# Two-layer gated trunk with dilated and forgetting attention in split float32r

A Trainium2 kernel in Tile, and a series of changes to it. Each change is traced through the code, then its result is given.

Each layer projects eight head pairs, runs four dilated and four forgetting-attention pairs, applies a gate, an output projection and a second gated projection. Operands are split into a high and a low `F32R` part, and `mm3` issues three matmuls per product. The class `Weights` streams weights through three `raw` buffers and five `whi`/`wlo` slots; `ready` allows a conversion into a reused slot only when the slot's earlier owner is in `freed`. The pair loop overlaps the projection of pair `p` with scores, transposes and value products of earlier pairs, using PSUM pools of two, two and four banks. Data dependencies and slot releases order the engines, `InOrder` keeps TensorE in program order, and `behind` adds issue-order edges on ScalarE and VectorE.

## The inputs

The reference program's inputs, by name, type and shape:

~~~text
x: float32 [1, 512, 1024]
p: float32 [2, 1, 512, 256]
positions: int32 [1, 512]
norm_g: float32 [2, 1024]
w_in: float32 [2, 1024, 4104]
b_f: float32 [2, 8]
qk_norm_g: float32 [2, 4, 64]
w_out: float32 [2, 1024, 1024]
w_ple: float32 [2, 256, 1024]
ple_norm_g: float32 [2, 1024]
w_ple_gate: float32 [2, 1024, 1024]
~~~

## The kernel

This version passes the check below.

~~~python
import math
from contextlib import ExitStack
import numpy as np
import concourse.bass as bass
import concourse.tile as tile
from concourse import mybir
F32 = mybir.dt.float32
F32R = mybir.dt.float32r
I32 = mybir.dt.int32
AF = mybir.ActivationFunctionType
ALU = mybir.AluOpType
AX = mybir.AxisListType
PSUM = bass.MemoryType.PSUM
P = 128
S = 512
D = 1024
DEPTH = 2
NK = D // P
NT = S // P
NPAIR = 8
NDIL = 4
HD = 64
EPS = 1e-6
BIG = 1e30
QW = 384
QW0 = 392
SLOT = 3 * QW0
NSLOT = 5
NRAW = 3
WARM = 9
PZ = 2
ON_POOL = ()
C2S, C3A, C3B, CG = 5, 1, 7, 5
LATE = 0
PA, PB, PC = 0, 1, 2
HALF_PI = float(np.float32(math.pi / 2))
PI_SAFE = 3.1415925
def two_pi_parts():
    parts, rest = [], 2.0 * math.pi
    for _ in range(5):
        e = math.floor(math.log2(rest))
        q = 2.0 ** (e - 4)
        c = math.floor(rest / q) * q
        parts.append(c)
        rest -= c
    parts.append(float(np.float32(rest)))
    return parts
def constants():
    i = np.arange(P)[:, None]
    j = np.arange(P)[None, :]
    ident = (i == j).astype(np.float32)
    causal = np.where(j <= i, 0.0, BIG)
    blocks = []
    for b in (3, 2, 1, 0):
        dist = b * P + i - j
        c = (dist <= 128).astype(int) + (dist % 4 == 0) + (dist % 16 == 0)
        c = np.where(dist >= 0, c, 0)
        blocks.append(np.where(c > 0, -np.log(np.maximum(c, 1)), BIG))
    md = np.concatenate(blocks, axis=1)
    return np.ascontiguousarray(
        np.concatenate([ident, causal, md], axis=1).astype(np.float32))
NCST = 2 * P + S
INV_FREQ = (1.0, 0.1939227432012558, 0.03760603070259094, 0.007292664609849453,
            0.0014142135623842478, 0.00027424818836152554, 5.3182957344688475e-05,
            1.0313385246263351e-05)
class InOrder:
    def __init__(self, tc, eng):
        self.tc, self.eng = tc, eng
    def matmul(self, *a, **k):
        return self.tc.keep_in_program_order(self.eng.matmul(*a, **k))
    def transpose(self, *a, **k):
        return self.tc.keep_in_program_order(self.eng.transpose(*a, **k))
class Weights:
    def __init__(self, nc, wp, rp, specs):
        self.nc, self.wp, self.rp, self.specs = nc, wp, rp, specs
        self.n_dma = self.n_conv = 0
        self.raw = {}
        self.tiles = {}
        self.own = {}
        self.at = (0, 0)
        self.by_slice = 0
        self.slots = []
        self.freed = set()
    def load(self):
        i = self.n_dma
        if i >= len(self.specs) or i - self.n_conv >= NRAW:
            return False
        name, src = self.specs[i]
        n = src.shape[1] * src.shape[2]
        r = self.rp.tile([P, SLOT], F32, tag="raw", name="raw")
        self.nc.sync.dma_start(r[:, :n].rearrange("p (a b) -> p a b", a=src.shape[1]), src)
        self.raw[i] = (r, n)
        self.n_dma += 1
        return True
    def slice_load(self):
        i, k = self.at
        name, src = self.specs[i]
        m = src.shape[2]
        if k == 0:
            n = src.shape[1] * m
            self.raw[i] = (self.rp.tile([P, SLOT], F32, tag="raw", name="raw"), n)
            self.n_dma = i + 1
        self.nc.sync.dma_start(self.raw[i][0][:, k * m:(k + 1) * m], src[:, k, :])
        self.at = (i, k + 1) if k + 1 < src.shape[1] else (i + 1, 0)
    def slice_conv(self):
        i, k = self.n_conv, self.by_slice
        name, src = self.specs[i]
        a, m = src.shape[1:]
        n = a * m
        if k == 0:
            self.cur = self.slot(name, a, n)
        hi, lo = self.cur
        sl = slice(k * m, (k + 1) * m)
        self.split(hi[:, sl], lo[:, sl], self.raw[i][0][:, sl])
        self.by_slice += 1
        if self.by_slice == a:
            self.raw.pop(i)
            self.n_conv, self.by_slice = i + 1, 0
    def slot(self, name, a, n):
        hi = self.wp.tile([P, SLOT], F32R, tag="whi", name="whi")
        lo = self.wp.tile([P, SLOT], F32R, tag="wlo", name="wlo")
        self.tiles[name] = (hi[:, :n].rearrange("p (a b) -> p a b", a=a),
                            lo[:, :n].rearrange("p (a b) -> p a b", a=a))
        self.slots.append(name)
        return hi, lo
    def split(self, hi, lo, r):
        eng = self.nc.gpsimd if self.n_conv in ON_POOL else self.nc.vector
        if self.n_conv == 0 and self.by_slice == 0:
            self.first = self.nc.vector.tensor_copy(hi, r)
        else:
            self.nc.scalar.activation(hi, r, AF.Copy)
        self.lo = eng.tensor_tensor(lo, r, hi.bitcast(F32), op=ALU.subtract)
    def ready(self):
        if self.n_conv >= len(self.specs):
            return False
        if self.specs[self.n_conv][0] in self.own:
            return True
        i = len(self.slots) - NSLOT
        return i < 0 or self.slots[i] in self.freed
    def pump(self, count=1):
        for _ in range(count):
            if not self.ready():
                return
            self.conv()
    def conv(self):
        nc = self.nc
        i = self.n_conv
        while self.n_dma <= i:
            self.load()
        name, src = self.specs[i]
        r, n = self.raw.pop(i)
        a = src.shape[1]
        if name in self.own:
            for k, (hi, lo) in enumerate(zip(*self.own[name])):
                self.split(hi, lo, r[:, k * n // a:(k + 1) * n // a])
        else:
            hi, lo = self.slot(name, a, n)
            self.split(hi[:, :n], lo[:, :n], r[:, :n])
        self.n_conv += 1
        while self.load():
            pass
    def get(self, name):
        while name not in self.tiles:
            assert self.ready(), name
            self.conv()
        return self.tiles[name]
    def done(self, name):
        self.freed.add(name)
def trunk(tc, ap):
    nc = tc.nc
    V, A, G, T = nc.vector, nc.scalar, nc.gpsimd, InOrder(tc, nc.tensor)
    ctx = ExitStack()
    with ctx:
        cp = ctx.enter_context(tc.tile_pool(name="cp", bufs=1))
        wp = ctx.enter_context(tc.tile_pool(name="wp", bufs=NSLOT))
        rp = ctx.enter_context(tc.tile_pool(name="rp", bufs=NRAW))
        zp = ctx.enter_context(tc.tile_pool(name="zp", bufs=5))
        tp = ctx.enter_context(tc.tile_pool(name="tp", bufs=2))
        sp = ctx.enter_context(tc.tile_pool(name="sp", bufs=4))
        psA = ctx.enter_context(tc.tile_pool(name="psA", bufs=2, space=PSUM))
        psM = ctx.enter_context(tc.tile_pool(name="psM", bufs=2, space=PSUM))
        psS = ctx.enter_context(tc.tile_pool(name="psS", bufs=4, space=PSUM))
        dp = ctx.enter_context(tc.tile_pool(name="dp", bufs=1, space=bass.MemoryType.DRAM))
        def ptile(pool, tag):
            return pool.tile([P, S], F32, tag=tag, name=tag)
        def pair(pool, tag):
            return [ptile(pool, tag) for _ in range(2)]
        specs = []
        for l in range(DEPTH):
            for p in range(NPAIR):
                src = ap["wq0"][l] if p == 0 else ap["wq"][l, p - 1]
                for s, (k0, k1) in enumerate(((0, 3), (3, 6), (6, 8))):
                    specs.append((("q", l, p, s), src[:, k0:k1, :]))
                specs.append((("g", l, p), ap["wg"][l, p]))
            for d in range(NK):
                specs.append((("o", l, d), ap["wo"][l, d]))
            specs.append((("pt", l), ap["pT"][l]))
            for d in range(NK):
                if d % 4 == 0:
                    specs.append((("p", l, d // 4), ap["wple"][l, d // 4]))
                specs.append((("pg", l, d), ap["wpg"][l, d]))
        W = Weights(nc, wp, rp, specs)
        X = [cp.tile([P, NK, S], F32R, name=f"X{i}") for i in range(2)]
        Y = [cp.tile([P, NK, S], F32R, name=f"Y{i}") for i in range(2)]
        U = [cp.tile([P, S], F32, name=f"U{i}") for i in range(NK)]
        cst = cp.tile([P, NCST], F32, name="cst")
        ident = cst[:, 0:P]
        causal = cst[:, P:2 * P]
        mask_dil = cst[:, 2 * P:]
        tri = cp.tile([P, 4 * P], F32R, name="tri")
        lf = cp.tile([P, NT, 40], F32R, name="lf")
        invf = cp.tile([P, 8], F32, name="invf")
        gn = cp.tile([P, DEPTH, NK], F32, name="gn")
        gp = cp.tile([P, DEPTH, NK], F32, name="gp")
        gq = cp.tile([P, DEPTH, 4], F32, name="gq")
        gr = cp.tile([P, DEPTH, 2, 16], F32, name="gr")
        bf = cp.tile([P, DEPTH, 8], F32, name="bf")
        posi = cp.tile([P, NT], I32, name="posi")
        cosT = cp.tile([P, NT, 8], F32, name="cosT")
        sinT = cp.tile([P, NT, 8], F32, name="sinT")
        nsinT = cp.tile([P, NT, 8], F32, name="nsinT")
        Cg = cp.tile([P, NT, 4, 16], F32, name="Cg")
        Sg = cp.tile([P, NT, 4, 16], F32, name="Sg")
        mhalf = cp.tile([P, 1], F32, name="mhalf")
        ones1 = cp.tile([P, 1], F32, name="ones1")
        acc = cp.tile([P, S], F32, name="acc")
        Rh = cp.tile([P, S], F32, name="Rh")
        V2 = [cp.tile([P, NT, 2, P], F32R, name=f"V2{i}") for i in range(2)]
        QQ = [cp.tile([P, S], F32R, name=f"QQ{i}") for i in range(2)]
        KK = [cp.tile([P, S], F32R, name=f"KK{i}") for i in range(2)]
        MF = cp.tile([P, 20, P], F32, name="MF")
        PT = [cp.tile([P, 13, P], F32R, name=f"PT{i}") for i in range(2)]
        for l in range(DEPTH):
            W.own[("pt", l)] = (QQ, KK)
        fx = cp.tile([P, NT, 8], F32, name="fx")
        hs = dp.tile([NK, P, S], F32, name="hs")
        cd = dp.tile([8, S], F32, name="cd")
        ang = cp.tile([P, NT, 8], F32, name="ang")
        quarter = cp.tile([P, 1], F32, name="quarter")
        def rope_angles():
            pf = sp.tile([P, NT], F32, tag="pf", name="pf", bufs=1)
            G.tensor_copy(pf, posi)
            G.tensor_tensor(ang, pf[:, :, None].to_broadcast([P, NT, 8]),
                            invf[:, None, :].to_broadcast([P, NT, 8]), op=ALU.mult)
            magic = 1.5 * 2.0 ** 23
            two_pi = float(np.float32(2.0 * math.pi))
            kk, pr = sinT, cosT
            for parts in (two_pi_parts(), (two_pi, 2.0 * math.pi - two_pi)):
                G.tensor_scalar(kk, ang, 1.0 / (2.0 * math.pi), magic, op0=ALU.mult, op1=ALU.add)
                G.tensor_scalar(kk, kk, magic, 1.0, op0=ALU.subtract, op1=ALU.mult)
                for c in parts:
                    G.tensor_scalar(pr, kk, c, 1.0, op0=ALU.mult, op1=ALU.mult)
                    G.tensor_tensor(ang, ang, pr, op=ALU.subtract)
            G.tensor_scalar(ang, ang, PI_SAFE, -PI_SAFE, op0=ALU.min, op1=ALU.max)
            G.memset(quarter, HALF_PI)
        xs = ap["xT"]
        warm = QQ[0]
        V.memset(warm[:, :P].bitcast(F32), 0.0)
        V.memset(ones1, 0.0)
        wps = ptile(psM, "psM")
        A.activation(mhalf, ones1, AF.Exp)
        for i in range(WARM):
            T.matmul(wps, warm[:, :P], warm[:, None, :P].to_broadcast([P, NT, P]), start=True,
                     stop=True)
        A.dma_start(gn, ap["gn"])
        A.dma_start(posi, ap["pos"])
        for d in range(NK):
            nc.sync.dma_start(U[d], xs[d])
            if d < 6:
                W.slice_load()
        for i, v in enumerate(INV_FREQ):
            G.memset(invf[:, i:i + 1], v)
        rope_angles()
        V.memset(mhalf, -0.5)
        V.memset(ones1, 1.0)
        G.memset(tri[:, P:].bitcast(F32), 1.0)
        G.memset(lf.bitcast(F32), 0.0)
        def small_loads():
            for dst, name in ((cst, "cst"), (gp, "gp"), (gq, "gq")):
                nc.sync.dma_start(dst, ap[name])
            for l in range(DEPTH):
                a = ap["qkg"]
                nc.sync.dma_start(gr[:, l], bass.AP(tensor=a.tensor, offset=a.offset + (l * 4 + 2) * HD,
                                              ap=[[0, P], [HD, 2], [1, 16]]))
                a = ap["bf"]
                nc.sync.dma_start(bf[:, l], bass.AP(tensor=a.tensor, offset=a.offset + l * 8,
                                              ap=[[0, P], [1, 8]]))
        def scale_columns():
            V.scalar_tensor_tensor(tri[:, 0:P], causal, 1.0, ident, op0=ALU.min,
                                   op1=ALU.add)
            for l in range(DEPTH):
                for kind in (2, 3):
                    for b in (0, 64):
                        G.memset(gq[b:b + 16, l, kind:kind + 1], 1.0)
                for kind in (0, 2):
                    G.tensor_scalar(gq[:, l, kind:kind + 1], gq[:, l, kind:kind + 1], -0.125, 1.0,
                                    op0=ALU.mult, op1=ALU.mult)
        def rope_base(after):
            with tc.issue_after(after.ins):
                A.activation(sinT, ang, AF.Sin)
                A.activation(cosT, ang, AF.Abs)
                A.activation(cosT, cosT, AF.Sin, scale=-1.0, bias=quarter)
            V.tensor_scalar(nsinT, sinT, -1.0, None, op0=ALU.mult)
        def rope_tables(l):
            for kind in range(2):
                for half in range(2):
                    def out(tab):
                        return tab[:, :, kind * 2:kind * 2 + 2, half * 8:half * 8 + 8]
                    def b(t8):
                        return t8[:, :, None, :].to_broadcast([P, NT, 2, 8])
                    def g(h):
                        return gr[:, l, kind, h * 8:h * 8 + 8][:, None, None, :].to_broadcast(
                            [P, NT, 2, 8])
                    V.tensor_tensor(out(Cg), b(cosT), g(half), op=ALU.mult)
                    V.tensor_tensor(out(Sg), b(nsinT if half == 0 else sinT), g(1 - half),
                                    op=ALU.mult)
        last = {}
        def behind(*engines):
            st = ExitStack()
            for e in engines:
                st.enter_context(tc.issue_after(last[e].ins))
            return st
        def square_acc(h, d, E=V):
            if d == 0:
                A.activation(acc, h, AF.Square)
            else:
                sq = tp.tile([P, S], F32, tag="sqh", name="sqh")
                done = A.activation(sq, h, AF.Square)
                E.tensor_tensor(acc, acc, sq, op=ALU.add)
                return done
        def split_gh(dst, h, g, d):
            hi, lo = dst
            A.activation(hi[:, d], h, AF.Copy, scale=g)
            V.scalar_tensor_tensor(lo[:, d], h, g, hi[:, d].bitcast(F32), op0=ALU.mult,
                                   op1=ALU.subtract)
        def finish_stats(pool, tag):
            ps = ptile(pool, tag)
            for t in range(NT):
                T.matmul(ps[:, t:t + 1], acc[:, t * P:(t + 1) * P], ones1, start=True, stop=True)
            m = sp.tile([P, NT], F32, tag="m", name="m")
            r = sp.tile([P, NT], F32, tag="r", name="r")
            E = sp.tile([P, NT], F32, tag="E", name="E")
            rh = sp.tile([P, NT], F32, tag="rh", name="rh")
            V.tensor_scalar(m, ps[:, :NT], 1.0 / D, EPS, op0=ALU.mult, op1=ALU.add)
            G.tensor_tensor(r, m, mhalf.to_broadcast([P, NT]), op=ALU.pow)
            V.tensor_scalar(E, m, EPS, None, op0=ALU.mult)
            V.tensor_scalar(rh, r, 0.5, None, op0=ALU.mult)
            return r, E, rh
        def replicate(rh, pool, tag):
            ps = ptile(pool, tag)
            for t in range(NT):
                T.transpose(ps[:, t * P:(t + 1) * P], rh[:, t:t + 1].to_broadcast([P, P]), ident)
            A.activation(Rh, ps, AF.Copy)
        def mm3(out, lh, ll, rh_, rl, first, last):
            T.matmul(out, lh, rh_, start=first, stop=False)
            T.matmul(out, lh, rl, start=False, stop=False)
            T.matmul(out, ll, rh_, start=False, stop=last)
        def proj(l, p, t, u, ps, k0, k1):
            w = QW0 if p == 0 else QW
            for k in range(k0, k1):
                s, kk = min(k // 3, 2), k - 3 * min(k // 3, 2)
                wh, wl = W.get(("q", l, p, s))
                tk = slice(t * P, (t + 1) * P)
                mm3(ps[:, :w], u[0][:, k, tk], u[1][:, k, tk], wh[:, kk, :], wl[:, kk, :],
                    k == 0, k == NK - 1)
                if t == NT - 1 and k in (2, 5, 7):
                    W.done(("q", l, p, s))
        def evac_proj_a(l, p, t, ps, st):
            if p == 0:
                sq = U[t][:, :2 * P].rearrange("p (h d) -> p h d", h=4)
            else:
                sq = tp.tile([P, 4, HD], F32, tag="sq", name="sq", bufs=1)
            A.activation(sq, ps[:, :2 * P].rearrange("p (h d) -> p h d", h=4), AF.Square)
            ms = sp.tile([P, 4], F32, tag="ms", name="ms")
            V.tensor_reduce(ms, sq, axis=AX.X, op=ALU.add)
            V.tensor_scalar(ms, ms, 1.0 / HD, st["E"][:, t:t + 1], op0=ALU.mult, op1=ALU.add)
            f = sp.tile([P, 4], F32, tag="f", name="f")
            G.tensor_tensor(f, ms, mhalf.to_broadcast([P, 4]), op=ALU.pow)
            if p == 0:
                V.scalar_tensor_tensor(fx[:, t], ps[:, QW:QW0], st["r"][:, t:t + 1], bf[:, l],
                                       op0=ALU.mult, op1=ALU.add)
            v2 = V2[p % 2]
            vps = ps[:, 2 * P:QW].rearrange("p (h d) -> p h d", h=2)
            last["A"] = A.activation(v2[:, t, :, 0:HD], vps, AF.Copy, scale=st["r"][:, t:t + 1])
            V.scalar_tensor_tensor(v2[:, t, :, HD:P], vps, st["r"][:, t:t + 1],
                                   v2[:, t, :, 0:HD].bitcast(F32), op0=ALU.mult, op1=ALU.subtract)
            return f
        def evac_proj_b(l, p, t, ps, f):
            z = zp.tile([P, 4, HD], F32, tag="z", name="z")
            last["V"] = V.tensor_tensor(z, ps[:, :2 * P].rearrange("p (h d) -> p h d", h=4),
                                        f[:, :, None].to_broadcast([P, 4, HD]), op=ALU.mult)
            if p < NDIL:
                E = V if t == NT - 1 or p == 0 else G
                tm = sp.tile([P, 4, 16], F32, tag="tm", name="tm", bufs=1)
                E.tensor_tensor(tm[:, :, 0:8], z[:, :, 8:16], Sg[:, t, :, 0:8], op=ALU.mult)
                E.tensor_tensor(tm[:, :, 8:16], z[:, :, 0:8], Sg[:, t, :, 8:16], op=ALU.mult)
                E.tensor_tensor(z[:, :, 0:16], z[:, :, 0:16], Cg[:, t], op=ALU.mult)
                done = E.tensor_tensor(z[:, :, 0:16], z[:, :, 0:16], tm, op=ALU.add)
                if E is V:
                    last["V"] = done
            return z
        def gate_mm(l, p, u, ps, k0, k1):
            wh, wl = W.get(("g", l, p))
            for k in range(k0, k1):
                mm3(ps, wh[:, k, :], wl[:, k, :], u[0][:, k], u[1][:, k], k == 0, k == NK - 1)
            if k1 == NK:
                W.done(("g", l, p))
        def gate_evac(p, ps):
            gt = U[5 + p % 2]
            th = tp.tile([P, S], F32, tag="sqh", name="sqh")
            last["V"] = V.tensor_tensor(gt, ps, Rh, op=ALU.mult)
            return (lambda: A.activation(th, gt, AF.Tanh)), lambda: V.scalar_tensor_tensor(gt, th, 1.0, gt, op0=ALU.add, op1=ALU.mult)
        def log_forget(l):
            t = [sp.tile([P, NT, 8], F32, tag=f"lf{i}", name=f"lf{i}", bufs=1) for i in range(4)]
            y, w, lw, e = t
            V.tensor_scalar(y, fx, -1.0, None, op0=ALU.mult)
            V.tensor_tensor(y, y, fx, op=ALU.max)
            A.activation(y, y, AF.Exp, scale=-1.0)
            V.tensor_scalar(w, y, 1.0, None, op0=ALU.add)
            A.activation(lw, w, AF.Ln)
            V.tensor_scalar(e, w, 1.0, None, op0=ALU.subtract)
            V.tensor_tensor(e, y, e, op=ALU.subtract)
            V.reciprocal(w, w)
            V.tensor_tensor(e, e, w, op=ALU.mult)
            V.tensor_tensor(lw, lw, e, op=ALU.add)
            V.scalar_tensor_tensor(fx, fx, 0.0, lw, op0=ALU.min, op1=ALU.subtract)
        def cumulate():
            ps = ptile(psM, "psM")
            A.activation(lf[:, :, 0:8], fx, AF.Copy)
            V.tensor_tensor(lf[:, :, 32:40], fx, lf[:, :, 0:8].bitcast(F32), op=ALU.subtract)
            for t in range(NT):
                n = (NT - t) * P
                T.matmul(ps[0:40, S - n:], lf[:, t], tri[:, :n], start=(t == 0),
                         stop=(t == NT - 1))
            c = tp.tile([8, S], F32, tag="ob", name="c")
            A.activation(c, ps[32:40], AF.Copy)
            V.tensor_tensor(c, ps[0:8], c, op=ALU.add)
            nc.sync.dma_start(cd, c)
        HALF = (slice(0, 64), slice(64, P))
        def fox_mask(j, qt):
            x0 = 7 + 3 * qt if j == 0 else 12 - 4 * qt
            return MF[:, x0:x0 + qt + 1].rearrange("p a b -> p (a b)")
        def bias_rows(a):
            for qt in range(NT):
                for j in range(2):
                    h = 2 * (a - NDIL) + j
                    n = (qt + 1) * P
                    nc.sync.dma_start(fox_mask(j, qt), cd[h:h + 1, :n].to_broadcast([P, n]))
        def bias_causal():
            for x in (MF[:, 7:20:4], MF[:, 3:13:3]):
                V.tensor_tensor(x, x, causal[:, None, :].to_broadcast([P, NT, P]), op=ALU.add)
        def flip(dst, src):
            for h in range(2):
                T.transpose(dst[h], src[HALF[h]], ident[HALF[h], HALF[h]])
        def att_z(z):
            ps = pair(psM, "psM")
            for t in range(NT):
                for c in (0, 2):
                    o = (c // 2 * NT + t) * 64
                    flip([x[:, o:o + 64] for x in ps],
                         z[t][:, c:c + 2].rearrange("p h d -> p (h d)"))
            return ps
        def att_qk(l, a, ps):
            kinds = (2, 3) if a < NDIL else (0, 1)
            g = gq[:, l, kinds[0]:kinds[0] + 1]
            hi, lo = (x.rearrange("p (t h c) -> p h t c", h=2, t=NT) for x in QQ)
            for h in range(2):
                src = ps[h][:, :256].rearrange("p (t c) -> p t c", t=NT)
                A.activation(hi[:, h], src, AF.Copy, scale=g)
                V.scalar_tensor_tensor(lo[:, h], src, g, hi[:, h].bitcast(F32), op0=ALU.mult,
                                       op1=ALU.subtract)
            g = gq[:, l, kinds[1]:kinds[1] + 1]
            hi, lo = (x.rearrange("p (h c) -> p h c", h=2) for x in KK)
            for h in range(2):
                src = ps[h][:, 256:]
                A.activation(hi[:, h], src, AF.Copy, scale=g)
                V.scalar_tensor_tensor(lo[:, h], src, g, hi[:, h].bitcast(F32), op0=ALU.mult,
                                       op1=ALU.subtract)
        def keys(x, j, nt):
            return x.rearrange("p (h t c) -> p t h c", h=2, t=NT)[HALF[j], :nt]
        def pseg(j, qt):
            if qt == 3:
                return U[3 * j][:, :]
            if qt == 2:
                return U[3 * j + 1][:, :384]
            if qt == 1:
                return U[2][:, 256 * j:256 * j + 256]
            return U[3 * j + 1][:, 384:512]
        def att_s(a):
            fox = a >= NDIL
            b3, b2, pm = pair(psS, "psS"), pair(psS, "psS"), pair(psM, "psM")
            tiles = {}
            for qt in (3, 2, 1, 0):
                n = (qt + 1) * P
                for j in range(2):
                    tiles[(j, qt)] = (pm[j][:, 256:384], pm[j][:, :256], b2[j][:, :384], b3[j])[qt]
                for i, (x, y) in enumerate(((0, 0), (0, 1), (1, 0))):
                    for j in range(2):
                        T.matmul(tiles[(j, qt)], QQ[x][HALF[j], qt * P:(qt + 1) * P],
                                 keys(KK[y], j, qt + 1), start=i == 0, stop=i == 2)
            for qt in (3, 2, 1, 0):
                n = (qt + 1) * P
                for j in range(2):
                    seg = pseg(j, qt)
                    mx = sp.tile([P, 1], F32, tag="mx", name="mx", bufs=8)
                    sm = sp.tile([P, 1], F32, tag="sm", name="sm", bufs=8)
                    mask = fox_mask(j, qt) if fox else mask_dil[:, S - n:]
                    V.tensor_tensor_reduce(seg, tiles[(j, qt)][:, :n], mask, 1.0, 3e38,
                                           ALU.add, ALU.min, mx)
                    A.activation(seg, seg, AF.Exp, bias=mx, scale=-1.0, accum_out=sm)
                    V.reciprocal(sm, sm)
                    G.tensor_scalar(seg, seg, sm, 1.0, op0=ALU.mult, op1=ALU.mult)
        KOFF = (1, 5, 8, 10)
        def att_blocks():
            return [[pseg(j, qt)[:, kt * P:(kt + 1) * P] for kt in range(NT)
                     for qt in range(kt, NT)] for j in range(2)]
        def att_tp(banks):
            for j, blocks in enumerate(att_blocks()):
                for i in range(8):
                    flip([x[:, i * 64:i * 64 + 64] for x in banks[j]], blocks[i])
        def att_tp2(b0):
            for j, blocks in enumerate(att_blocks()):
                for i in range(2):
                    T.transpose(b0[:, (2 * j + i) * P:(2 * j + i + 1) * P], blocks[i + 8], ident)
        def halve(hi, lo, src):
            last["A"] = A.activation(hi, src, AF.Copy)
            last["V"] = V.tensor_tensor(lo, src, hi.bitcast(F32), op=ALU.subtract)
        def att_pt2(b0, j=None, pt=PT):
            jj = range(2) if j is None else range(j, j + 1)
            for x0, x1 in ((jj[0], jj[-1] + 1),):
                src = b0[:, 2 * P * x0:2 * P * x1].rearrange("p (a b) -> p a b", b=P)
                halve(*[x[:, 9 + 2 * x0:9 + 2 * x1] for x in pt], src)
        def att_pt(j, banks, pt=PT):
            for h in range(2):
                halve(*[x[:, 1:9, HALF[h]] for x in pt],
                      banks[j][h].rearrange("p (a c) -> p a c", a=8))
        def att_pv(a, j, pt=PT, pool=psS, tag="psS"):
            ps = ptile(pool, tag)
            v2 = V2[a % 2]
            for i in range(2):
                for kt in range(NT):
                    if kt < 2:
                        rhs = pt[i][:, KOFF[kt]:KOFF[kt] + NT - kt]
                    elif kt == 2:
                        rhs = pt[i][:, 8:10 + 2 * j:1 + 2 * j]
                    else:
                        rhs = pt[i][:, 10 + 2 * j]
                    T.matmul(ps[:, kt * P:], v2[:, kt, j], rhs, start=(kt == 0 and i == 0),
                             stop=(kt == NT - 1 and i == 1))
            b = slice(64 * j, 64 * j + 64)
            tm = tp.tile([HD, S], F32, tag="ob", name="ob")
            last["A"] = A.activation(tm, ps[64:128], AF.Copy)
            last["V"] = V.tensor_tensor(U[7][b], ps[0:64], tm, op=ALU.add)
        def att_o(a, dst):
            V.tensor_tensor(U[7], U[7], U[5 + a % 2], op=ALU.mult)
            A.activation(dst[0][:, a], U[7], AF.Copy)
            V.tensor_tensor(dst[1][:, a], U[7], dst[0][:, a].bitcast(F32), op=ALU.subtract)
        gh, oo = X, Y
        stats0 = None
        def four():
            return pair(psA, "psA") + pair(psM, "psM")
        first = four()
        for d in range(NK):
            if d == 0:
                W.slice_conv()
                with tc.issue_after(W.first.ins):
                    split_gh(gh, U[d], gn[:, 0, d:d + 1], d)
            else:
                split_gh(gh, U[d], gn[:, 0, d:d + 1], d)
                W.slice_conv()
            if d == 2:
                W.slice_load()
                W.slice_load()
                small_loads()
            tail = square_acc(U[d], d)
            if d == NK - 1:
                while W.load():
                    pass
                W.pump(PZ)
                stats0 = finish_stats(psS, "psS")
                rope_base(tail)
                rope_tables(0)
            if d == 0:
                wh, wl = (x[:, :QW0] for x in W.cur)
                for i in range(3):
                    for t in range(NT):
                        T.matmul(first[t][:, :QW0], gh[i % 2][:, 0, t * P:(t + 1) * P],
                                 wl if i == 2 else wh, start=i == 0, stop=False)
            for t in range(NT if d > 0 else 0):
                proj(0, 0, t, gh, first[t], d, d + 1)
        for l in range(DEPTH):
            u = gh
            st = {}
            zs = {}
            cur = {}
            def pj(p, t, k0=0, k1=NK):
                if k0 == 0:
                    cur[t] = ptile(psA, "psA")
                proj(l, p, t, u, cur[t], k0, k1)
            def ev(p, t):
                f = evac_proj_a(l, p, t, cur[t], st)
                zs[(p, t)] = evac_proj_b(l, p, t, cur[t], f)
            dps = {}
            def part(d, k0, k1, ps=None):
                if k0 == 0:
                    dps[d] = ptile(psA, "psA") if ps is None else ps
                wh, wl = W.get(("o", l, d))
                for k in range(k0, k1):
                    mm3(dps[d], wh[:, k, :], wl[:, k, :], oo[0][:, k], oo[1][:, k], k == 0,
                        k == NK - 1)
                if k1 == NK:
                    W.done(("o", l, d))
            def zt(p):
                return [zs[(p, t)] for t in range(NT)]
            if l > 0:
                first = four()
                for t in (2, 3, 0, 1):
                    proj(l, 0, t, u, first[t], 0, NK - 1)
                stats0 = finish_stats(psS, "psS")
                for t in range(NT):
                    proj(l, 0, t, u, first[t], NK - 1, NK)
            st["r"], st["E"], rh = stats0
            W.pump(PA)
            W.pump(PB)
            fs = {}
            for t in range(NT + 1):
                if t < NT:
                    cur[t] = first[t]
                    fs[t] = evac_proj_a(l, 0, t, cur[t], st)
                if t > 0:
                    zs[(0, t - 1)] = evac_proj_b(l, 0, t - 1, cur[t - 1], fs[t - 1])
                if t == 1:
                    W.pump(PC)
            gps = ptile(psS, "psS")
            gate_mm(l, 0, u, gps, 0, NK)
            replicate(rh, psS, "psS")
            if l == 0:
                scale_columns()
            for f in gate_evac(0, gps):
                f()
            for p in range(1, NPAIR):
                a, b = p - 1, p - 2
                if p == 2:
                    log_forget(l)
                if p == 7 and l + 1 < DEPTH:
                    rope_tables(l + 1)
                if p == 1:
                    pj(p, 0)
                    pj(p, 1)
                    ev(p, 0)
                    att_qk(l, 0, att_z(zt(0)))
                    W.pump(2)
                else:
                    pj(p, 0, 0, 6)
                    att_pv(b, 0)
                    att_pt(1, tps)
                    pj(p, 0, 6, NK)
                    pj(p, 1, 0, 3)
                    att_pv(b, 1)
                    pj(p, 1, 3, NK)
                    ev(p, 0)
                    with behind("A", "V"):
                        W.pump()
                    att_o(b, oo)
                ev(p, 1)
                if p > 1:
                    with behind("A", "V"):
                        W.pump()
                if a >= NDIL:
                    with behind("V"):
                        bias_causal()
                pj(p, 2)
                ev(p, 2)
                att_s(a)
                if NDIL <= p < NPAIR and a >= NDIL:
                    bias_rows(p)
                pj(p, 3)
                ev(p, 3)
                if p == NDIL:
                    cumulate()
                    bias_rows(p)
                gps = ptile(psA, "psA")
                gate_mm(l, p, u, gps, 0, NK)
                with behind("A", "V"):
                    W.pump()
                tps = [pair(psS, "psS") for _ in range(2)]
                att_tp(tps)
                pqk = att_z(zt(p))
                tpb = ptile(psA, "psA")
                att_tp2(tpb)
                tanh, rest = gate_evac(p, gps)
                att_pt(0, tps)
                with behind("A"):
                    tanh()
                att_pt2(tpb)
                with behind("A", "V"):
                    W.pump()
                last["V"] = W.lo
                att_qk(l, p, pqk)
                with behind("V"):
                    rest()
            a, b = NPAIR - 1, NPAIR - 2
            part(0, 0, 5)
            att_pv(b, 0)
            att_pt(1, tps)
            with behind("A", "V"):
                W.pump()
            part(0, 5, 6)
            part(1, 0, 3)
            att_pv(b, 1)
            with behind("A", "V"):
                W.pump()
            part(1, 3, 5)
            att_o(b, oo)
            with behind("V"):
                bias_causal()
            att_s(a)
            PT1 = [x.rearrange("p k s -> p (k s)")[:, :13 * P].rearrange("p (a b) -> p a b", a=13)
                   for x in u]
            part(1, 5, 6)
            W.pump()
            part(0, 6, 7)
            part(1, 6, 7)
            part(2, 0, 5, ptile(psS, "psS"))
            W.pump()
            tps = [pair(psM, "psM"), pair(psS, "psS")]
            tpb = ptile(psS, "psS")
            att_tp(tps)
            att_tp2(tpb)
            part(2, 5, 7)
            att_pt(0, tps)
            att_pt2(tpb, 0)
            att_pt(1, tps, PT1)
            att_pt2(tpb, 1, PT1)
            att_pv(a, 0, PT, psM, "psM")
            att_pv(a, 1, PT1)
            W.pump()
            part(3, 0, 7, ptile(psS, "psS"))
            att_o(a, oo)
            src = xs if l == 0 else hs
            for d in range(NK):
                nc.sync.dma_start(U[d], src[d])
            pg = X if gh is X else Y
            for d in range(NK):
                part(d, 7 if d < 4 else 0, NK, ptile(psS, "psS") if d > 5 else None)
                V.tensor_tensor(U[d], U[d], dps[d], op=ALU.add)
                split_gh(pg, U[d], gp[:, l, d:d + 1], d)
                square_acc(U[d], d)
                W.pump()
            nxt = Y if gh is X else X
            gps = {}
            pps = {}
            def pgate(d, k0, k1, c=slice(0, S)):
                if d not in gps or c.start > 0:
                    gps[d] = ptile(psA, "psA")
                wh, wl = W.get(("pg", l, d))
                for k in range(k0, k1):
                    mm3(gps[d][:, c], wh[:, k, :], wl[:, k, :], pg[0][:, k, c], pg[1][:, k, c],
                        k == 0, k == NK - 1)
                if k1 == NK and c.stop == S:
                    W.done(("pg", l, d))
            def gated_a(d, c):
                th = tp.tile([P, S], F32, tag="sqh", name="sqh")
                last["V"] = V.tensor_tensor(th[:, c], gps[d][:, c], Rh[:, c], op=ALU.mult)
                A.activation(th[:, c], th[:, c], AF.Tanh)
                return th
            def gated_b(d, c, th):
                V.scalar_tensor_tensor(th[:, c], th[:, c], 1.0, pps[d][:, c], op0=ALU.add,
                                       op1=ALU.mult)
                V.scalar_tensor_tensor(U[d][:, c], th[:, c], 0.5, U[d][:, c], op0=ALU.mult,
                                       op1=ALU.add)
            def gated(d, c):
                gated_b(d, c, gated_a(d, c))
            def ple(d, n=slice(0, S)):
                pps[d] = ptile(psS, "psS")
                wh, wl = W.get(("p", l, d // 4))
                for k in range(2):
                    c = slice((d % 4) * P, (d % 4 + 1) * P)
                    mm3(pps[d][:, n], wh[:, k, c], wl[:, k, c], QQ[k][:, n], KK[k][:, n], k == 0,
                        k == 1)
                if d % 4 == 3 and n.stop == S:
                    W.done(("p", l, d // 4))
            for d in range(NK):
                if d == 0:
                    ple(0)
                    pgate(0, 0, NK - 1)
                    ple(1)
                    pgate(1, 0, NK - 1)
                    pgate(0, NK - 1, NK)
                    _, _, rh = finish_stats(psM, "psM")
                    pgate(1, NK - 1, NK)
                    ple(2)
                    replicate(rh, psM, "psM")
                    ple(3)
                elif d > 1:
                    end = l == DEPTH - 1 and d == NK - 1
                    if d > 3 and not end:
                        ple(d)
                    if not end:
                        pgate(d, 0, NK)
                if l < DEPTH - 1:
                    gated(d, slice(0, S))
                    nc.sync.dma_start(hs[d], U[d])
                    split_gh(nxt, U[d], gn[:, l + 1, d:d + 1], d)
                    square_acc(U[d], d)
                elif d < NK - 1:
                    gated(d, slice(0, S))
                    nc.sync.dma_start(ap["out"][d], U[d])
                else:
                    halves = (slice(0, 256), slice(256, S))
                    ths = []
                    for c in halves:
                        pgate(d, 0, NK, c)
                        ths.append(gated_a(d, c))
                    for c, th in zip(halves, ths):
                        ple(d, c)
                        gated_b(d, c, th)
                        nc.sync.dma_start(ap["out"][d][:, c], U[d][:, c])
                with behind("V"):
                    W.pump()
            gh, oo = nxt, pg
def layout(inputs):
    f = {k: np.asarray(v) for k, v in inputs.items()}
    c = np.ascontiguousarray
    w = f["w_in"].reshape(DEPTH, NK, P, -1)
    w = w.transpose(0, 2, 1, 3)
    offs = {"q": (0, 2056), "k": (512, 2568), "v": (1024, 3080), "g": (1536, 3592)}
    def cols(kind, p):
        o = offs[kind][1] + p * P if p < NDIL else offs[kind][0] + (p - NDIL) * P
        return w[..., o:o + P]
    wq = [np.concatenate([cols("q", p), cols("k", p), cols("v", p)], axis=-1) for p in range(NPAIR)]
    wq0 = np.concatenate([wq[0], w[..., 2048:2056]], axis=-1)
    def tiles(a):
        L, K, N = a.shape
        return c(a.reshape(L, K // P, P, N // P, P).transpose(0, 3, 2, 1, 4))
    g = f["qk_norm_g"]
    return {
        "xT": c(f["x"].reshape(S, D).T.reshape(NK, P, S)),
        "pT": c(f["p"].reshape(DEPTH, S, 2, P).transpose(0, 3, 2, 1)),
        "pos": c(f["positions"].reshape(NT, P).T),
        "gn": c(f["norm_g"].reshape(DEPTH, NK, P).transpose(2, 0, 1)),
        "gp": c(f["ple_norm_g"].reshape(DEPTH, NK, P).transpose(2, 0, 1)),
        "gq": c(np.concatenate([g, g], axis=-1).transpose(2, 0, 1)),
        "qkg": c(g),
        "bf": c(f["b_f"]),
        "wq0": c(wq0),
        "wq": c(np.stack(wq[1:], axis=1)),
        "wg": c(np.stack([cols("g", p) for p in range(NPAIR)], axis=1)),
        "wo": tiles(np.concatenate([f["w_out"][:, 512:], f["w_out"][:, :512]], axis=1)),
        "wpg": tiles(f["w_ple_gate"]),
        "wple": c(f["w_ple"].reshape(DEPTH, 2, P, 2, 512).transpose(0, 3, 2, 1, 4)),
        "cst": constants(),
    }
def kernel(**inputs):
    import concourse.bacc as _bacc
    import concourse.tile as _tile
    from concourse import mybir as _mybir
    from concourse.bass_utils import run_bass_kernel_spmd as _run
    nc = _bacc.Bacc("TRN2", target_bir_lowering=False, num_devices=1)
    arrays, ap = {}, {}
    for name, a in layout(inputs).items():
        arrays[f"in_{name}_dram"] = a
        ap[name] = nc.dram_tensor(f"in_{name}_dram", a.shape, _mybir.dt.from_np(a.dtype),
                                  kind="ExternalInput").ap()
    ap["out"] = nc.dram_tensor("out_0_dram", (NK, P, S), F32, kind="ExternalOutput").ap()
    with _tile.TileContext(nc) as tc:
        trunk(tc, ap)
    r = _run(nc, [arrays], core_ids=[0])
    got = r.results[0]["out_0_dram"]
    return np.ascontiguousarray(got.reshape(D, S).T).reshape(1, S, D)
~~~

## The check

Each version is built for the chip and then run in the instruction-level simulator with its race detector on. The run must end, and the outputs must be finite and agree with the reference within bounds. A version can fail by a data race (a PSUM bank conflict among them), a semaphore race, a deadlock, NaN or inf, wrong values, a read of memory that it has not written, or a refusal by the build. The simulator fills memory that was never written with NaN and refuses most reads of bytes that still belong to an earlier tile. Tile gives a tile its slot at its first write; tiles of one tag take their slots in the order in which the code first writes them, while other ready work may be reordered; a deadlock over slots is found when the kernel is built.

## Change 1, to the kernel above

~~~diff
--- before.py
+++ after.py
@@ -703,13 +703,11 @@
             part(0, 0, 5)
             att_pv(b, 0)
             att_pt(1, tps)
-            with behind("A", "V"):
-                W.pump()
+            W.pump()
             part(0, 5, 6)
             part(1, 0, 3)
             att_pv(b, 1)
-            with behind("A", "V"):
-                W.pump()
+            W.pump()
             part(1, 3, 5)
             att_o(b, oo)
             with behind("V"):
@@ -717,6 +715,8 @@
             att_s(a)
             PT1 = [x.rearrange("p k s -> p (k s)")[:, :13 * P].rearrange("p (a b) -> p a b", a=13)
                    for x in u]
+            for x in PT1:
+                G.memset(x[:, 0].bitcast(F32), 0.0)
             part(1, 5, 6)
             W.pump()
             part(0, 6, 7)
~~~

The change drops the `behind("A", "V")` ordering from two `W.pump()` calls after the pair loop and has GpSimd zero block 0 of both `PT1` views. Two things are to be checked: whether the last projection and gate reads of the `u` columns under `PT1[:, 0]` come before the memset, and whether the unordered conversions still obtain their `whi`, `wlo` and `raw` slots without a deadlock.

`u` is the pair of `gh` tiles, [P, 8, 512] each, so block 0 of a `PT1` view is `u[i][:, 0, 0:128]`. Its last projection read is in `pj(p, 0, 0, 6)` at `p == 7`, and its last gate read is in `gate_mm(l, p, u, gps, 0, NK)` at `p == 7`. Both stand before `G.memset(x[:, 0].bitcast(F32), 0.0)` and touch the same tile, so the memset waits for them. Later `att_pv(a, 1, PT1)` takes blocks 1–4, 5–7, 8 with 11, and 12, and `split_gh(pg, ...)` at `d == 0` rewrites the columns. The zeros reach no result.

Within a layer, 35 weight tiles have taken slots when the pair loop ends: 32 for `q` and `g`, then `o` 0 to 2. The two pumps convert `("o", l, 3)` and `("o", l, 4)`. `ready` tests entries 30 and 31, `("q", l, 7, 2)` and `("g", l, 7)`, whose last matmuls precede `part(0, 0, 5)` on TensorE and need neither conversion. The `raw` load for spec `i + 3` waits for the two `split` reads of spec `i`. No circle closes.

Verdict: it passes the check.

Result: the version passed the check.

## Change 2, to the kernel above

~~~diff
--- before.py
+++ after.py
@@ -549,8 +549,8 @@
                              stop=(kt == NT - 1 and i == 1))
             b = slice(64 * j, 64 * j + 64)
             tm = tp.tile([HD, S], F32, tag="ob", name="ob")
-            last["A"] = A.activation(tm, ps[64:128], AF.Copy)
-            last["V"] = V.tensor_tensor(U[7][b], ps[0:64], tm, op=ALU.add)
+            A.activation(tm, ps[64:128], AF.Copy)
+            V.tensor_tensor(U[7][b], ps[0:64], tm, op=ALU.add)
         def att_o(a, dst):
             V.tensor_tensor(U[7], U[7], U[5 + a % 2], op=ALU.mult)
             A.activation(dst[0][:, a], U[7], AF.Copy)
@@ -561,13 +561,8 @@
             return pair(psA, "psA") + pair(psM, "psM")
         first = four()
         for d in range(NK):
-            if d == 0:
-                W.slice_conv()
-                with tc.issue_after(W.first.ins):
-                    split_gh(gh, U[d], gn[:, 0, d:d + 1], d)
-            else:
-                split_gh(gh, U[d], gn[:, 0, d:d + 1], d)
-                W.slice_conv()
+            split_gh(gh, U[d], gn[:, 0, d:d + 1], d)
+            W.slice_conv()
             if d == 2:
                 W.slice_load()
                 W.slice_load()
@@ -580,13 +575,7 @@
                 stats0 = finish_stats(psS, "psS")
                 rope_base(tail)
                 rope_tables(0)
-            if d == 0:
-                wh, wl = (x[:, :QW0] for x in W.cur)
-                for i in range(3):
-                    for t in range(NT):
-                        T.matmul(first[t][:, :QW0], gh[i % 2][:, 0, t * P:(t + 1) * P],
-                                 wl if i == 2 else wh, start=i == 0, stop=False)
-            for t in range(NT if d > 0 else 0):
+            for t in range(NT):
                 proj(0, 0, t, gh, first[t], d, d + 1)
         for l in range(DEPTH):
             u = gh
~~~

The change stops `att_pv` recording its instructions in `last`, and in the first normalisation loop handles `d == 0` like every other `d`, with `split_gh` before `slice_conv` and all matmuls through `proj`. Two things are to be checked: whether each later `behind` finds entries in `last` that create no cycle, and whether `proj` at `d == 0` reads only converted slices and starts each `first` bank once.

Inside the pair loop, `att_pv(b, 0)` and `att_pv(b, 1)` are followed by `ev(p, 0)`, which stores new `last["A"]` and `last["V"]` before the next `behind("A", "V")`. After the loop, the pump following `att_pv(b, 1)` and the `behind("V")` around `bias_causal()` find the `halve` instructions that `att_pt(1, tps)` recorded. The earliest `behind`, after `gate_mm` at `p == 1`, follows several `ev` calls, so both keys exist. Each recorded instruction stands earlier in the code than the block held behind it, as data producers do, so every edge points forward and no cycle forms.

At `d == 0`, `split_gh` writes column block 0 of both `gh` tiles. `slice_conv` then converts columns 0 to 391 of `("q", 0, 0, 0)`, and `slot` enters the name in `tiles`. `proj(0, 0, t, gh, first[t], 0, 1)` has `s = 0`, `kk = 0` and reads `wh[:, 0, :]`, those same 392 columns. `mm3` starts only its first matmul at `k == 0`: one start per `first` tile, and each tile of 512 fp32 is its own bank.

Verdict: it passes the check.

Result: the version passed the check.

## Change 3, on top of change 2

~~~diff
--- before.py
+++ after.py
@@ -125,7 +125,7 @@
         return hi, lo
     def split(self, hi, lo, r):
         eng = self.nc.gpsimd if self.n_conv in ON_POOL else self.nc.vector
-        if self.n_conv == 0 and self.by_slice == 0:
+        if self.n_conv == 0 and self.by_slice < 2:
             self.first = self.nc.vector.tensor_copy(hi, r)
         else:
             self.nc.scalar.activation(hi, r, AF.Copy)
@@ -424,10 +424,10 @@
             V.tensor_tensor(e, e, w, op=ALU.mult)
             V.tensor_tensor(lw, lw, e, op=ALU.add)
             V.scalar_tensor_tensor(fx, fx, 0.0, lw, op0=ALU.min, op1=ALU.subtract)
+            A.activation(lf[:, :, 0:8], fx, AF.Copy)
+            V.tensor_tensor(lf[:, :, 32:40], fx, lf[:, :, 0:8].bitcast(F32), op=ALU.subtract)
         def cumulate():
             ps = ptile(psM, "psM")
-            A.activation(lf[:, :, 0:8], fx, AF.Copy)
-            V.tensor_tensor(lf[:, :, 32:40], fx, lf[:, :, 0:8].bitcast(F32), op=ALU.subtract)
             for t in range(NT):
                 n = (NT - t) * P
                 T.matmul(ps[0:40, S - n:], lf[:, t], tri[:, :n], start=(t == 0),
@@ -448,7 +448,7 @@
                     nc.sync.dma_start(fox_mask(j, qt), cd[h:h + 1, :n].to_broadcast([P, n]))
         def bias_causal():
             for x in (MF[:, 7:20:4], MF[:, 3:13:3]):
-                V.tensor_tensor(x, x, causal[:, None, :].to_broadcast([P, NT, P]), op=ALU.add)
+                last["V"] = V.tensor_tensor(x, x, causal[:, None, :].to_broadcast([P, NT, P]), op=ALU.add)
         def flip(dst, src):
             for h in range(2):
                 T.transpose(dst[h], src[HALF[h]], ident[HALF[h], HALF[h]])
@@ -507,8 +507,9 @@
                     mask = fox_mask(j, qt) if fox else mask_dil[:, S - n:]
                     V.tensor_tensor_reduce(seg, tiles[(j, qt)][:, :n], mask, 1.0, 3e38,
                                            ALU.add, ALU.min, mx)
-                    A.activation(seg, seg, AF.Exp, bias=mx, scale=-1.0, accum_out=sm)
-                    V.reciprocal(sm, sm)
+                    last["A"] = A.activation(seg, seg, AF.Exp, bias=mx, scale=-1.0,
+                                             accum_out=sm)
+                    last["V"] = V.reciprocal(sm, sm)
                     G.tensor_scalar(seg, seg, sm, 1.0, op0=ALU.mult, op1=ALU.mult)
         KOFF = (1, 5, 8, 10)
         def att_blocks():
@@ -539,13 +540,14 @@
             v2 = V2[a % 2]
             for i in range(2):
                 for kt in range(NT):
+                    q0 = min(kt, 2)
                     if kt < 2:
                         rhs = pt[i][:, KOFF[kt]:KOFF[kt] + NT - kt]
                     elif kt == 2:
                         rhs = pt[i][:, 8:10 + 2 * j:1 + 2 * j]
                     else:
-                        rhs = pt[i][:, 10 + 2 * j]
-                    T.matmul(ps[:, kt * P:], v2[:, kt, j], rhs, start=(kt == 0 and i == 0),
+                        rhs = pt[i][:, 0:11 + 2 * j:10 + 2 * j]
+                    T.matmul(ps[:, q0 * P:], v2[:, kt, j], rhs, start=(kt == 0 and i == 0),
                              stop=(kt == NT - 1 and i == 1))
             b = slice(64 * j, 64 * j + 64)
             tm = tp.tile([HD, S], F32, tag="ob", name="ob")
@@ -575,7 +577,15 @@
                 stats0 = finish_stats(psS, "psS")
                 rope_base(tail)
                 rope_tables(0)
-            for t in range(NT):
+            if d < 3:
+                wh, wl = (x[:, d * QW0:(d + 1) * QW0] for x in W.cur)
+                for i in range(3):
+                    for t in range(NT):
+                        T.matmul(first[t][:, :QW0], gh[i % 2][:, d, t * P:(t + 1) * P],
+                                 wl if i == 2 else wh, start=d == 0 and i == 0, stop=False)
+            if d == 2:
+                W.done(("q", 0, 0, 0))
+            for t in range(NT if d > 2 else 0):
                 proj(0, 0, t, gh, first[t], d, d + 1)
         for l in range(DEPTH):
             u = gh
@@ -625,18 +635,18 @@
             replicate(rh, psS, "psS")
             if l == 0:
                 scale_columns()
-            for f in gate_evac(0, gps):
-                f()
+            tanh, rest = gate_evac(0, gps)
+            tanh()
             for p in range(1, NPAIR):
                 a, b = p - 1, p - 2
-                if p == 2:
-                    log_forget(l)
-                if p == 7 and l + 1 < DEPTH:
-                    rope_tables(l + 1)
                 if p == 1:
                     pj(p, 0)
                     pj(p, 1)
+                    with behind("A", "V"):
+                        log_forget(l)
                     ev(p, 0)
+                    with behind("V"):
+                        rest()
                     att_qk(l, 0, att_z(zt(0)))
                     W.pump(2)
                 else:
@@ -694,16 +704,17 @@
             att_pt(1, tps)
             with behind("A", "V"):
                 W.pump()
+            last["V"] = W.lo
+            with behind("V"):
+                bias_causal()
             part(0, 5, 6)
             part(1, 0, 3)
             att_pv(b, 1)
+            part(1, 3, 5)
+            att_o(b, oo)
+            att_s(a)
             with behind("A", "V"):
                 W.pump()
-            part(1, 3, 5)
-            att_o(b, oo)
-            with behind("V"):
-                bias_causal()
-            att_s(a)
             PT1 = [x.rearrange("p k s -> p (k s)")[:, :13 * P].rearrange("p (a b) -> p a b", a=13)
                    for x in u]
             part(1, 5, 6)
@@ -741,7 +752,7 @@
             pps = {}
             def pgate(d, k0, k1, c=slice(0, S)):
                 if d not in gps or c.start > 0:
-                    gps[d] = ptile(psA, "psA")
+                    gps[d] = ptile(psM, "psM") if d == 2 else ptile(psA, "psA")
                 wh, wl = W.get(("pg", l, d))
                 for k in range(k0, k1):
                     mm3(gps[d][:, c], wh[:, k, :], wl[:, k, :], pg[0][:, k, c], pg[1][:, k, c],
@@ -805,8 +816,11 @@
                         ple(d, c)
                         gated_b(d, c, th)
                         nc.sync.dma_start(ap["out"][d][:, c], U[d][:, c])
-                with behind("V"):
+                with behind(*("V" if d == 0 else "")):
                     W.pump()
+                if d == 2 and l + 1 < DEPTH:
+                    with behind("V"):
+                        rope_tables(l + 1)
             gh, oo = nxt, pg
 def layout(inputs):
     f = {k: np.asarray(v) for k, v in inputs.items()}
~~~

The change reorders log-forget, gate, mask, rope-table and weight-conversion work, issues the first three slices' matmuls term by term, and widens the `kt == 3` matmul in `att_pv` to two blocks. Two things are to be checked: whether block 0 of `PT` and `PT1` holds zeros when `att_pv` reads it, and whether `fx` is complete when `log_forget` runs before `ev(p, 0)`.

`att_pt` writes blocks `1:9` of its `pt` tiles and `att_pt2` writes `9:13`, so the pair loop fills blocks 1 to 12 of `PT`. The changed `kt == 3` operand is `pt[i][:, 0:11 + 2 * j:10 + 2 * j]`: blocks 0 and 10 for `j == 0`, 0 and 12 for `j == 1`. The first call is `att_pv(b, 0)` at `p == 2`, starting with `i == 0`. Its matmuls for `kt` 0, 1 and 2 take blocks 1–4, 5–7 and 8–9, written at `p == 1`. The `kt == 3` matmul then streams block 0 of `PT[0]`, which neither writer covers, into columns 256 to 383. On a chip, stale bytes would enter the sum.

Block 0 of `PT1` is a second fault: it holds the scaled activations of `u[i][:, 0, 0:128]`, written but not zero. `att_pv(a, 1, PT1)` follows the loop, so it is met later.

`fx[:, t]` is written under `if p == 0:` for all four `t` before the pair loop, so `log_forget` sees it complete. The version stops on the unwritten part of `PT[0]`.

Verdict: it reads memory that it has not written, or goes out of bounds.

Result: the version read memory that it had not written, or went out of bounds.

~~~text
RuntimeError: Attempt to read data for sbuf tensor PT0_122 (id: 44) accessed memory that's partially uninitialized
~~~

## Change 4, to the kernel above

~~~diff
--- before.py
+++ after.py
@@ -260,8 +260,7 @@
         wps = ptile(psM, "psM")
         A.activation(mhalf, ones1, AF.Exp)
         for i in range(WARM):
-            T.matmul(wps, warm[:, :P], warm[:, None, :P].to_broadcast([P, NT, P]), start=True,
-                     stop=True)
+            T.matmul(wps, warm[:, :P], warm, start=True, stop=True)
         A.dma_start(gn, ap["gn"])
         A.dma_start(posi, ap["pos"])
         for d in range(NK):
@@ -273,6 +272,8 @@
         rope_angles()
         V.memset(mhalf, -0.5)
         V.memset(ones1, 1.0)
+        for j in range(2):
+            G.memset(PT[j][:, 0].bitcast(F32), 0.0)
         G.memset(tri[:, P:].bitcast(F32), 1.0)
         G.memset(lf.bitcast(F32), 0.0)
         def small_loads():
@@ -349,7 +350,8 @@
         def replicate(rh, pool, tag):
             ps = ptile(pool, tag)
             for t in range(NT):
-                T.transpose(ps[:, t * P:(t + 1) * P], rh[:, t:t + 1].to_broadcast([P, P]), ident)
+                T.matmul(ps[:, t * P:(t + 1) * P], rh[:, t:t + 1].to_broadcast([P, P]), ident,
+                         start=True, stop=True)
             A.activation(Rh, ps, AF.Copy)
         def mm3(out, lh, ll, rh_, rl, first, last):
             T.matmul(out, lh, rh_, start=first, stop=False)
~~~

The change feeds the warm-up matmuls all of `warm` instead of a broadcast, zeroes block 0 of each `PT` tile, and replaces the transposes in `replicate` with matmuls against `ident`. Two things are to be checked: whether the four `start=True` matmuls into one `ps` bank leave each other's columns intact, and whether every column of `QQ[0]` that the warm-up reads has been written.

In `replicate`, each `t` writes its own 128 columns, `ps[:, t * P:(t + 1) * P]`, with one matmul. The Trainium skill's page "PSUM — Partial Sum Buffer" says that a first matmul clears the written-bits of its whole bank but leaves the data. Nothing accumulates afterwards in these columns, so the four starts keep each other's results. The product of the broadcast `rh` column with `ident` gives `rh[n]` in column `n` of every row, as the transpose did.

`warm` is `QQ[0]`, [P, 512]. `V.memset(warm[:, :P].bitcast(F32), 0.0)` covers columns 0 to 127. The changed line `T.matmul(wps, warm[:, :P], warm, start=True, stop=True)` streams all 512 columns as the moving operand. The other writers of `QQ[0]`, `att_qk` from `p == 1` on and the later `pt` conversion, come after the warm-up loop. The first of the nine warm-up matmuls therefore reads 384 columns that hold no written data.

Only the simulator's rule is broken: `wps` is a scratch target, and the later groups in its bank open with a start.

Verdict: it reads memory that it has not written, or goes out of bounds.

Result: the version read memory that it had not written, or went out of bounds.

~~~text
RuntimeError: Attempt to read data for sbuf tensor QQ0_117 (id: 39) accessed memory that's partially uninitialized
~~~

## Change 5, to the kernel above

~~~diff
--- before.py
+++ after.py
@@ -125,7 +125,7 @@
         return hi, lo
     def split(self, hi, lo, r):
         eng = self.nc.gpsimd if self.n_conv in ON_POOL else self.nc.vector
-        if self.n_conv == 0 and self.by_slice == 0:
+        if self.n_conv == 0 and self.by_slice < 2:
             self.first = self.nc.vector.tensor_copy(hi, r)
         else:
             self.nc.scalar.activation(hi, r, AF.Copy)
@@ -424,10 +424,10 @@
             V.tensor_tensor(e, e, w, op=ALU.mult)
             V.tensor_tensor(lw, lw, e, op=ALU.add)
             V.scalar_tensor_tensor(fx, fx, 0.0, lw, op0=ALU.min, op1=ALU.subtract)
+            A.activation(lf[:, :, 0:8], fx, AF.Copy)
+            V.tensor_tensor(lf[:, :, 32:40], fx, lf[:, :, 0:8].bitcast(F32), op=ALU.subtract)
         def cumulate():
             ps = ptile(psM, "psM")
-            A.activation(lf[:, :, 0:8], fx, AF.Copy)
-            V.tensor_tensor(lf[:, :, 32:40], fx, lf[:, :, 0:8].bitcast(F32), op=ALU.subtract)
             for t in range(NT):
                 n = (NT - t) * P
                 T.matmul(ps[0:40, S - n:], lf[:, t], tri[:, :n], start=(t == 0),
@@ -448,7 +448,7 @@
                     nc.sync.dma_start(fox_mask(j, qt), cd[h:h + 1, :n].to_broadcast([P, n]))
         def bias_causal():
             for x in (MF[:, 7:20:4], MF[:, 3:13:3]):
-                V.tensor_tensor(x, x, causal[:, None, :].to_broadcast([P, NT, P]), op=ALU.add)
+                last["V"] = V.tensor_tensor(x, x, causal[:, None, :].to_broadcast([P, NT, P]), op=ALU.add)
         def flip(dst, src):
             for h in range(2):
                 T.transpose(dst[h], src[HALF[h]], ident[HALF[h], HALF[h]])
@@ -507,8 +507,9 @@
                     mask = fox_mask(j, qt) if fox else mask_dil[:, S - n:]
                     V.tensor_tensor_reduce(seg, tiles[(j, qt)][:, :n], mask, 1.0, 3e38,
                                            ALU.add, ALU.min, mx)
-                    A.activation(seg, seg, AF.Exp, bias=mx, scale=-1.0, accum_out=sm)
-                    V.reciprocal(sm, sm)
+                    last["A"] = A.activation(seg, seg, AF.Exp, bias=mx, scale=-1.0,
+                                             accum_out=sm)
+                    last["V"] = V.reciprocal(sm, sm)
                     G.tensor_scalar(seg, seg, sm, 1.0, op0=ALU.mult, op1=ALU.mult)
         KOFF = (1, 5, 8, 10)
         def att_blocks():
@@ -553,8 +554,9 @@
             last["V"] = V.tensor_tensor(U[7][b], ps[0:64], tm, op=ALU.add)
         def att_o(a, dst):
             V.tensor_tensor(U[7], U[7], U[5 + a % 2], op=ALU.mult)
-            A.activation(dst[0][:, a], U[7], AF.Copy)
-            V.tensor_tensor(dst[1][:, a], U[7], dst[0][:, a].bitcast(F32), op=ALU.subtract)
+            last["A"] = A.activation(dst[0][:, a], U[7], AF.Copy)
+            last["V"] = V.tensor_tensor(dst[1][:, a], U[7], dst[0][:, a].bitcast(F32),
+                                        op=ALU.subtract)
         gh, oo = X, Y
         stats0 = None
         def four():
@@ -580,13 +582,15 @@
                 stats0 = finish_stats(psS, "psS")
                 rope_base(tail)
                 rope_tables(0)
-            if d == 0:
-                wh, wl = (x[:, :QW0] for x in W.cur)
+            if d < 3:
+                wh, wl = (x[:, d * QW0:(d + 1) * QW0] for x in W.cur)
                 for i in range(3):
                     for t in range(NT):
-                        T.matmul(first[t][:, :QW0], gh[i % 2][:, 0, t * P:(t + 1) * P],
-                                 wl if i == 2 else wh, start=i == 0, stop=False)
-            for t in range(NT if d > 0 else 0):
+                        T.matmul(first[t][:, :QW0], gh[i % 2][:, d, t * P:(t + 1) * P],
+                                 wl if i == 2 else wh, start=d == 0 and i == 0, stop=False)
+            if d == 2:
+                W.done(("q", 0, 0, 0))
+            for t in range(NT if d > 2 else 0):
                 proj(0, 0, t, gh, first[t], d, d + 1)
         for l in range(DEPTH):
             u = gh
@@ -636,18 +640,18 @@
             replicate(rh, psS, "psS")
             if l == 0:
                 scale_columns()
-            for f in gate_evac(0, gps):
-                f()
+            tanh, rest = gate_evac(0, gps)
+            tanh()
             for p in range(1, NPAIR):
                 a, b = p - 1, p - 2
-                if p == 2:
-                    log_forget(l)
-                if p == 7 and l + 1 < DEPTH:
-                    rope_tables(l + 1)
                 if p == 1:
                     pj(p, 0)
                     pj(p, 1)
+                    with behind("A", "V"):
+                        log_forget(l)
                     ev(p, 0)
+                    with behind("V"):
+                        rest()
                     att_qk(l, 0, att_z(zt(0)))
                     W.pump(2)
                 else:
@@ -705,16 +709,17 @@
             att_pt(1, tps)
             with behind("A", "V"):
                 W.pump()
+            last["V"] = W.lo
+            with behind("V"):
+                bias_causal()
             part(0, 5, 6)
             part(1, 0, 3)
             att_pv(b, 1)
+            part(1, 3, 5)
+            att_o(b, oo)
+            att_s(a)
             with behind("A", "V"):
                 W.pump()
-            part(1, 3, 5)
-            att_o(b, oo)
-            with behind("V"):
-                bias_causal()
-            att_s(a)
             PT1 = [x.rearrange("p k s -> p (k s)")[:, :13 * P].rearrange("p (a b) -> p a b", a=13)
                    for x in u]
             part(1, 5, 6)
@@ -752,7 +757,7 @@
             pps = {}
             def pgate(d, k0, k1, c=slice(0, S)):
                 if d not in gps or c.start > 0:
-                    gps[d] = ptile(psA, "psA")
+                    gps[d] = ptile(psM, "psM") if d == 2 else ptile(psA, "psA")
                 wh, wl = W.get(("pg", l, d))
                 for k in range(k0, k1):
                     mm3(gps[d][:, c], wh[:, k, :], wl[:, k, :], pg[0][:, k, c], pg[1][:, k, c],
@@ -816,8 +821,11 @@
                         ple(d, c)
                         gated_b(d, c, th)
                         nc.sync.dma_start(ap["out"][d][:, c], U[d][:, c])
-                with behind("V"):
+                with behind(*("V" if d == 0 else "")):
                     W.pump()
+                if d == 2 and l + 1 < DEPTH:
+                    with behind("V"):
+                        rope_tables(l + 1)
             gh, oo = nxt, pg
 def layout(inputs):
     f = {k: np.asarray(v) for k, v in inputs.items()}
~~~

The change issues the first three slices' matmuls term by term, moves log-forget, gate, mask and rope-table work to other points, and records more instructions in `last`. Two things are to be checked: whether the `first` banks accumulate every term with one start each before `W.done(("q", 0, 0, 0))`, and whether the moved `rope_tables(l + 1)` writes `Cg` and `Sg` only after their last readers in layer `l`.

For `d < 3` the three passes multiply `gh[0]` by `wh`, `gh[1]` by `wh` and `gh[0]` by `wl`, which are the three terms of `mm3`. `W.cur` is replaced only when `slice_conv` runs with `k == 0`, at `d` 0, 3 and 6, so columns `d * QW0` to `(d + 1) * QW0` are the slice just converted. `start=d == 0 and i == 0` gives four starts, one in each of four separate banks. Each bank receives 9 terms before `W.done(("q", 0, 0, 0))`, and `proj` adds 15 more for `d` 3 to 7, with the stop at `k == 7`. All 24 terms join one group per bank.

`Cg` and `Sg` are read in `evac_proj_b` under `if p < NDIL:`, so layer 0's last reader is `p == 3`, `t == 3`. The moved `rope_tables(l + 1)` stands at `d == 2` of the final loop, after the whole pair loop, and runs only for `l == 0`. Its VectorE writes touch the same tiles and wait for those reads. Layer 1's first reader, `evac_proj_b(l, 0, 0, ...)`, stands after it and waits for the new tables.

Verdict: it passes the check.

Result: the version passed the check.

## Change 6, on top of change 5

~~~diff
--- before.py
+++ after.py
@@ -28,6 +28,7 @@
 NSLOT = 5
 NRAW = 3
 WARM = 9
+EARLY = 4
 PZ = 2
 ON_POOL = ()
 C2S, C3A, C3B, CG = 5, 1, 7, 5
@@ -452,13 +453,19 @@
         def flip(dst, src):
             for h in range(2):
                 T.transpose(dst[h], src[HALF[h]], ident[HALF[h], HALF[h]])
-        def att_z(z):
+        def z_blocks(z):
             ps = pair(psM, "psM")
+            blocks = []
             for t in range(NT):
                 for c in (0, 2):
                     o = (c // 2 * NT + t) * 64
-                    flip([x[:, o:o + 64] for x in ps],
-                         z[t][:, c:c + 2].rearrange("p h d -> p (h d)"))
+                    blocks.append(([x[:, o:o + 64] for x in ps],
+                                   z[t][:, c:c + 2].rearrange("p h d -> p (h d)")))
+            return ps, blocks
+        def att_z(z):
+            ps, blocks = z_blocks(z)
+            for d, s in blocks:
+                flip(d, s)
             return ps
         def att_qk(l, a, ps):
             kinds = (2, 3) if a < NDIL else (0, 1)
@@ -515,14 +522,20 @@
         def att_blocks():
             return [[pseg(j, qt)[:, kt * P:(kt + 1) * P] for kt in range(NT)
                      for qt in range(kt, NT)] for j in range(2)]
-        def att_tp(banks):
+        def att_tp(banks, b0, more=()):
+            a, b = [], []
             for j, blocks in enumerate(att_blocks()):
-                for i in range(8):
-                    flip([x[:, i * 64:i * 64 + 64] for x in banks[j]], blocks[i])
-        def att_tp2(b0):
-            for j, blocks in enumerate(att_blocks()):
-                for i in range(2):
-                    T.transpose(b0[:, (2 * j + i) * P:(2 * j + i + 1) * P], blocks[i + 8], ident)
+                a += [([x[:, i * 64:i * 64 + 64] for x in banks[j]], blocks[i]) for i in range(8)]
+                b += [([b0[:, n * P + h * 64:n * P + h * 64 + 64] for h in range(2)], blocks[8 + i])
+                      for i, n in enumerate((2 * j, 2 * j + 1))]
+            a += more
+            order = a + b, a[:EARLY] + b + a[EARLY:]
+            for n, both in enumerate(zip(*order)):
+                for h, (d, s) in enumerate(both):
+                    T.transpose(d[h], s[HALF[h]], ident[HALF[h], HALF[h]])
+                if n == EARLY + len(b) - 1:
+                    seen = sp.tile([P, 1], F32, tag="seen", name="seen")
+                    A.activation(seen, b0[:, P - 1:P], AF.Copy)
         def halve(hi, lo, src):
             last["A"] = A.activation(hi, src, AF.Copy)
             last["V"] = V.tensor_tensor(lo, src, hi.bitcast(F32), op=ALU.subtract)
@@ -688,10 +701,9 @@
                 with behind("A", "V"):
                     W.pump()
                 tps = [pair(psS, "psS") for _ in range(2)]
-                att_tp(tps)
-                pqk = att_z(zt(p))
+                pqk, blocks = z_blocks(zt(p))
                 tpb = ptile(psA, "psA")
-                att_tp2(tpb)
+                att_tp(tps, tpb, blocks)
                 tanh, rest = gate_evac(p, gps)
                 att_pt(0, tps)
                 with behind("A"):
@@ -730,8 +742,7 @@
             W.pump()
             tps = [pair(psM, "psM"), pair(psS, "psS")]
             tpb = ptile(psS, "psS")
-            att_tp(tps)
-            att_tp2(tpb)
+            att_tp(tps, tpb)
             part(2, 5, 7)
             att_pt(0, tps)
             att_pt2(tpb, 0)
~~~

The change merges the attention and `z` transposes into one `att_tp`, which issues the two 64-row halves in different block orders and adds a ScalarE read of `b0` into `seen`. Two things are to be checked: whether the `b0` column that `seen` reads is written by then, and whether transposes from different row halves are never in flight together in the `b0` bank.

`order` gives half 0 the sequence `a + b` and half 1 `a[:EARLY] + b + a[EARLY:]`. With four entries in `b`, half 1 visits them at `n` 4 to 7. At `n == 4` it transposes a 64 by 128 source into `b0[:, 64:128]`, on all 128 partitions. `A.activation(seen, b0[:, P - 1:P], AF.Copy)` is issued after `n == 7` and reads column 127, which that transpose wrote.

Half 0 reaches `b` at `n` 24 to 27 in the pair loop, where `a` holds 16 plus 8 entries, and at 16 to 19 after it. The Trainium skill's page "PSUM — Partial Sum Buffer" says that writes from different row tiles into one bank and quadrant collide when they overlap in time, so program order is not enough. Accesses to one bank of a tile are serialized across engines: `seen` waits for half 1's four writes, and half 0's writes wait for `seen`. TensorE thus waits on a ScalarE read that follows those writes' completion.

For entries of `a`, half 0 writes only the `d[0]` banks and half 1 only the `d[1]` banks. No bank takes both halves unordered.

Verdict: it passes the check.

Result: the version passed the check.
